# A change to a kernel

A Trainium2 kernel in Tile. Each change is traced through the code before it is run; then its result is given, and at the end why.

## The inputs

From the reference program:

~~~python
D_MODEL = 2048
BATCH = 1
SEQ = 256
DEPTH = 2
N_A = DEPTH // 2
N_B = DEPTH - N_A
MIX_W = D_MODEL
MEM_HEADS = 4
MEM_HEAD_DIM = 128
MEM_W = MEM_HEADS * MEM_HEAD_DIM
CHUNK = 128
G_HEADS = 12
G_DIM = 128
G_W = G_HEADS * G_DIM
MLA_HEADS = 12
NOPE_DIM = 128
ROPE_DIM = 64
V_DIM = 128
Q_RANK = 512
KV_RANK = 512
Q_BLOCK = 128
ROPE_THETA = 10000.0
D_FF = 5632
CONV_W = 3
EPS = 1e-6
kernel_name = "yoco_gmlp_mla_memxattn_convffn"
_drawn_inputs = setup_inputs
def setup_inputs(seed: int = 0) -> dict:
    key = jax.random.key(seed)
    ks = jax.random.split(key, 26)
    def nrm(k, shape, scale):
        return jax.random.normal(k, shape, jnp.float32) * scale
    def gain(k, shape):
        return 1.0 + 0.05 * jax.random.normal(k, shape, jnp.float32)
    D = D_MODEL
    return {
        "x": nrm(ks[0], (BATCH, SEQ, D), 1.0),
        "mem": nrm(ks[1], (BATCH, 256, D), 1.0),
        "positions": (jnp.arange(SEQ, dtype=jnp.int32)[None, :]
                      + jax.random.randint(ks[2], (BATCH, 1), 0, 1024, dtype=jnp.int32)),
        "g_mix": gain(ks[3], (DEPTH, D)),
        "g_ffn": gain(ks[4], (DEPTH, D)),
        "g_final": gain(ks[5], (D,)),
        "w_in_a": nrm(ks[6], (N_A, D, 2 * G_W + MEM_W), D ** -0.5),
        "g_v": gain(ks[7], (N_A, G_W)),
        "w_sp": nrm(ks[8], (N_A, G_HEADS, CHUNK, CHUNK), CHUNK ** -0.5),
        "b_sp": 1.0 + 0.1 * jax.random.normal(ks[9], (N_A, G_HEADS, CHUNK), jnp.float32),
        "g_kv": gain(ks[10], (D,)),
        "w_kv_a": nrm(ks[11], (D, KV_RANK + ROPE_DIM), D ** -0.5),
        "g_kv_lat": gain(ks[12], (KV_RANK,)),
        "w_in_b": nrm(ks[13], (N_B, D, Q_RANK + MEM_W), D ** -0.5),
        "g_q_lat": gain(ks[14], (N_B, Q_RANK)),
        "w_uq": nrm(ks[15], (N_B, Q_RANK, MLA_HEADS * (NOPE_DIM + ROPE_DIM)), Q_RANK ** -0.5),
        "w_uk": nrm(ks[16], (N_B, KV_RANK, MLA_HEADS, NOPE_DIM), KV_RANK ** -0.5),
        "w_uv": nrm(ks[17], (N_B, KV_RANK, MLA_HEADS, V_DIM), KV_RANK ** -0.5),
        "g_mem": gain(ks[18], (DEPTH, D)),
        "w_mem_kv": nrm(ks[19], (DEPTH, D, 2 * MEM_W), D ** -0.5),
        "w_out": nrm(ks[20], (DEPTH, MIX_W, D), MIX_W ** -0.5),
        "w_ffn_up": nrm(ks[21], (DEPTH, D, 2 * D_FF), D ** -0.5),
        "conv_w": nrm(ks[22], (DEPTH, CONV_W, 2 * D_FF), CONV_W ** -0.5),
        "conv_b": nrm(ks[23], (DEPTH, 2 * D_FF), 0.01),
        "w_ffn_down": nrm(ks[24], (DEPTH, D_FF, D), D_FF ** -0.5),
    }
def setup_inputs(seed=0):
    import zlib
    import numpy as np
    out = dict(_drawn_inputs(seed))
    spreads = {}
    factors = {'g_v': 3.061,
     'g_kv': 5.241,
     'g_kv_lat': 5.228,
     'g_q_lat': 8.0,
     'g_mem': 8.0,
     'conv_b': 6.249}
    for name, (base, spread) in spreads.items():
        noise = np.random.default_rng([zlib.crc32(name.encode()), seed]).standard_normal(out[name].shape)
        drawn = base * np.exp(spread * noise) if base else spread * noise
        out[name] = __import__('jax').numpy.asarray(drawn.astype(out[name].dtype))
    for name, factor in factors.items():
        out[name] = (out[name] * factor).astype(out[name].dtype)
    return out
~~~

## The kernel

This version passes the check below. Parts that the changes do not touch are left out, as marked.

~~~python
import math
from contextlib import ExitStack
import concourse.bass as bass
import concourse.tile as tile
from concourse import mybir
from concourse.masks import make_identity
F32 = mybir.dt.float32
F32R = mybir.dt.float32r
I32 = mybir.dt.int32
BF16 = mybir.dt.bfloat16
AF = mybir.ActivationFunctionType
ALU = mybir.AluOpType
AX = mybir.AxisListType
P = 128
D = 2048
S = 256
NB = D // P
GH = 12
GW = GH * 128
MH = 4
MW = 512
FF = 5632
FB = FF // P
QR = 512
KR = 512
ROPE = 64
HALF = ROPE // 2
THETA = 10000.0
EPS = 1e-6
FF_GROUPS = (4, 4, 3)
def exact_pieces(value, bits, count):
    pieces, rest = [], value
# ... lines 33 to 41 left out
def two_pi_pieces(scale, bits, count):
    from fractions import Fraction
    digits = Fraction(
        "6.283185307179586476925286766559005768394338798750211641949889184615632812572417997256069650684234136"
    ) * Fraction(scale)
    out = []
    rest = digits
    for _ in range(count):
        e = 0
        while Fraction(2) ** (e + 1) <= rest:
            e += 1
        while Fraction(2) ** e > rest:
            e -= 1
        q = Fraction(2) ** (e - bits + 1)
        p = (rest // q) * q
        out.append(float(p))
        rest -= p
    return out
class Kernel:
# ... lines 61 to 65 left out
        self.cp = pool("cp")
# ... lines 67 to 72 left out
    def psum(self, dt=F32):
        return self.ps.tile([P, 512], dt, tag="ps", name=self.uid("ps"))
    def tmp(self, pool, shape, tag, bufs=2, dt=F32):
        return pool.tile(shape, dt, tag=tag, name=self.uid(tag), bufs=bufs)
    def chunk(self, src, nk, ncol, gains=None, twice=False, heads=None):
# ... lines 78 to 110 left out
    def rows(self, w, c0, ncol):
        v = w.rearrange("(k p) c -> p k c", p=P)
        return lambda k, nk: v[:, k : k + nk, c0 : c0 + ncol]
# ... lines 114 to 121 left out
    def gemm_fm(self, src, kbs, nblk, rhs, evict, nk=2, gain=None, hooks={}):
        accs = [self.psum() for _ in range(nblk)]
        for c in range(0, len(kbs), nk):
            g = None if gain is None else [gain(kbs[c + i]) for i in range(nk)]
            hi, lo = self.chunk(src(kbs[c], nk), nk, nblk * P, g)
            for b in range(nblk):
                cols = slice(b * P, (b + 1) * P)
                for i in range(nk):
                    kk = c + i
                    self.mm_fm(accs[b], hi[:, i, cols], lo[:, i, cols], rhs(kbs[kk]), kk == 0, kk == len(kbs) - 1)
            for f in hooks.get(c // nk, ()):
                f()
        for b in range(nblk):
            evict(b, accs[b])
# ... lines 136 to 138 left out
        mm(acc, xh, wh, start=first, stop=False)
        mm(acc, xh, wl, start=False, stop=False)
        mm(acc, xl, wh, start=False, stop=last)
    def gemm_tm(self, src, nkb, ncol, lhs, evict, nk=2, gain=None, hooks={}):
        accs = [self.psum() for _ in range(2)]
        for c in range(0, nkb, nk):
            g = None if gain is None else [gain(c + i) for i in range(nk)]
            hi, lo = self.chunk(src(c, nk), nk, ncol, g)
            for tb in range(2):
                for i in range(nk):
                    k = c + i
                    self.mm_tm(accs[tb][:, :ncol], lhs(k), tb, hi[:, i, :], lo[:, i, :], k == 0, k == nkb - 1)
            for f in hooks.get(c // nk, ()):
                f()
        for tb in range(2):
            evict(tb, accs[tb])
    def join(self, acc, out=None):
# ... lines 156 to 158 left out
        self.nc.vector.tensor_tensor(o, acc[:, :S], cr, ALU.add)
        return o
    def split(self, hl, x):
        nc = self.nc
        nc.scalar.activation(hl[:, :S], x, AF.Copy)
        nc.vector.tensor_tensor(hl[:, S:], x, hl[:, :S].bitcast(F32), ALU.subtract)
    def split_gain(self, hl, x, g):
        nc = self.nc
        nc.scalar.activation(hl[:, :S], x, AF.Copy, scale=g)
        nc.vector.scalar_tensor_tensor(hl[:, S:], x, g, hl[:, :S].bitcast(F32), ALU.mult, ALU.subtract)
    def rstd(self, out, sums, n, pool, tag):
        nc = self.nc
        shape = list(sums.shape)
        v = self.tmp(pool, shape, tag + "v", 1)
        r = self.tmp(pool, shape, tag + "r", 1)
        q = self.tmp(pool, shape, tag + "q", 1)
        nc.vector.tensor_scalar(v, sums, 1.0 / n, EPS, ALU.mult, ALU.add)
        nc.scalar.activation(r, v, AF.Sqrt)
        nc.vector.reciprocal(r, r)
        nc.vector.tensor_tensor(q, r, r, ALU.mult)
        nc.vector.tensor_tensor(q, q, v, ALU.mult)
        nc.vector.tensor_scalar(q, q, -0.5, 1.5, ALU.mult, ALU.add)
        nc.vector.tensor_tensor(out, r, q, ALU.mult)
    def rstd_bc(self, out, ssum, n):
        acc = self.psum()
        self.nc.tensor.matmul(acc[:, :S], self.ones, ssum, start=True, stop=True)
        self.rstd(out, acc[:, :S], n, self.cp, "rb")
    def rstd_tok(self, out, ssum, n):
        acc = self.psum()
        for tb in range(2):
            self.nc.tensor.matmul(acc[:, 2 * tb : 2 * tb + 2], ssum[:, tb * P : (tb + 1) * P], self.ones[:, 0:2], start=True, stop=True)
        a = acc[:, 0:4].rearrange("p (a b) -> p a b", b=2)[:, :, 0]
        self.rstd(out, a, n, self.cp, "rt")
    def square_add(self, ssum, x, first, pool):
        nc = self.nc
        if first:
            nc.gpsimd.tensor_tensor(ssum, x, x, ALU.mult)
        else:
            q = self.tmp(pool, [P, S], "sq", 2)
            nc.gpsimd.tensor_tensor(q, x, x, ALU.mult)
            nc.gpsimd.tensor_tensor(ssum, ssum, q, ALU.add)
    def constants(self):
        nc, cp = self.nc, self.cp
        self.ident = cp.tile([P, P], F32, name="ident")
        make_identity(nc, self.ident)
        self.ones = cp.tile([P, P], F32, name="ones")
        nc.vector.memset(self.ones, 1.0)
        self.gT = cp.tile([P, 148], F32, name="gT")
        self.cT = cp.tile([P, 2, 4, FB * 2], F32, name="cT")
        self.g = {}
        self.ng = 0
    def masks(self):
        nc, cp = self.nc, self.cp
        self.keep = cp.tile([P, P], F32, name="keep")
        nc.gpsimd.memset(self.keep, 1.0)
        nc.gpsimd.affine_select(
            out=self.keep, in_=self.keep, compare_op=ALU.is_ge, fill=0.0, base=0, pattern=[[1, P]], channel_multiplier=-1
        )
        i4 = self.ident.rearrange("p (h a d) -> p h a d", h=2, a=2)
        self.swap = cp.tile([P, P], F32, name="swap")
        s4 = self.swap.rearrange("p (h a d) -> p h a d", h=2, a=2)
        for a in range(2):
            nc.gpsimd.tensor_copy(s4[:, :, a, :], i4[:, :, 1 - a, :])
# ... lines 222 to 228 stand in the diff
        )
        nc.vector.tensor_copy(self.maskb, m)
    def gains(self, names):
        nc, t = self.nc, self.t
        raw = self.tmp(self.gp, [P, P], "graw", 2)
        r = 0
        for name in names:
            src = t[name] if len(t[name].shape) == 1 else t[name].rearrange("l d -> (l d)")
            src = src.rearrange("(k p) -> k p", p=P)
            n = src.shape[0]
            nc.sync.dma_start(out=raw[r : r + n, :], in_=src)
            self.g[name] = self.ng + r
            r += n
        acc = self.psum()
        nc.tensor.transpose(acc[:, :r], raw[:r, :], self.ident[:r, :r])
        nc.vector.tensor_copy(self.gT[:, self.ng : self.ng + r], acc[:, :r])
        self.ng += r
    def conv_consts(self, l):
        nc, t = self.nc, self.t
        nf = 2 * FB
        acc = self.psum()
        for j in range(4):
            cr = self.tmp(self.gp, [nf, P], "craw", 4)
            src = t["conv_w"][l, j] if j < 3 else t["conv_b"][l]
            nc.sync.dma_start(out=cr, in_=src.rearrange("(k p) -> k p", p=P))
            nc.tensor.transpose(acc[:, j * nf : (j + 1) * nf], cr, self.ident[:nf, :nf])
        nc.vector.tensor_copy(self.cT[:, l], acc[:, : 4 * nf].rearrange("p (j k) -> p j k", j=4))
# ... lines 256 to 303 stand in the diff
            self.nc.sync.dma_start(out=tok[tb][:, c], in_=src[tb * P : (tb + 1) * P, c])
    def token_transpose(self, tok, h, put):
        for k in range(4 * h, 4 * h + 4, 2):
            acc = self.psum()
            for i in range(2):
                for tb in range(2):
                    self.nc.tensor.transpose(
# ... lines 311 to 327 stand in the diff
        for tb in range(2):
            dg = self.tmp(self.cp, [P, P], "diag", 2)
            nc.vector.tensor_scalar(dg, self.ident, r[:, tb : tb + 1], None, ALU.mult)
            nc.tensor.matmul(acc[:, tb * P : (tb + 1) * P], self.ones, dg, start=True, stop=True)
        nc.scalar.activation(out, acc[:, :S], AF.Copy)
    def start(self):
        nc, t, tc = self.nc, self.t, self.tc
        self.x = self.ap.tile([P, NB, S], F32, name="xT")
        self.xhl = self.ap.tile([P, NB, 512], F32R, tag="xhl", name=self.uid("xhl"))
        mhl = self.ap.tile([P, NB, 512], F32R, tag="big", name=self.uid("memhl"))
        self.kT = [pool.tile([P, MH, S], F32, name=self.uid("kT")) for pool in (self.mk, self.cp)]
        self.mv = [pool.tile([P, 2, MW], F32, name=self.uid("mv")) for pool in (self.mk, self.cp)]
        self.rt = self.cp.tile([P, 2], F32, name="rt0")
        self.rb = self.tmp(self.cp, [P, S], "rbc", 2)
        with tc.tile_pool(name="st", bufs=1) as st:
            self.gp = st
            mtok = [st.tile([P, D], F32, name=f"mtok{tb}") for tb in range(2)]
            xtok = [st.tile([P, D], F32, name=f"xtok{tb}") for tb in range(2)]
            mrt = st.tile([P, 2], F32, name="mrt")
            mrb = st.tile([P, S], F32, name="mrb")
            def put_mem(k, acc):
                a = acc.rearrange("p (k s) -> p k s", k=2)
                hi = mhl[:, k : k + 2, :S]
                nc.scalar.activation(hi, a, AF.Copy)
                nc.vector.tensor_tensor(mhl[:, k : k + 2, S:], a, hi.bitcast(F32), ALU.subtract)
            def put_x(k, acc):
                for i in range(2):
                    self.split_gain(self.xhl[:, k + i, :], acc[:, i * S : (i + 1) * S], self.gain("g_mix", k + i))
                nc.scalar.activation(self.x[:, k : k + 2, :], acc.rearrange("p (k s) -> p k s", k=2), AF.Copy)
            def mem_piece(h):
                return lambda: (self.token_load(t["mem"][0], mtok, h), self.token_transpose(mtok, h, put_mem))
            load = lambda h: lambda: self.token_load(t["x"][0], xtok, h)
            trans = lambda h: lambda: self.token_transpose(xtok, h, put_x)
            self.token_load(t["mem"][0], mtok, 0)
            self.gains(("g_mem",))
# ... lines 363 to 378 stand in the diff
                kT, v = self.kT[l], self.mv[l]
                def ek(b, acc):
                    nc.gpsimd.tensor_tensor(kT[:, b, :], self.join(acc), mrb, ALU.mult)
                def ev(tb, acc):
                    nc.scalar.activation(v[:, tb, :], acc, AF.Copy, scale=mrt[:, tb : tb + 1])
                m = lambda k: mhl[:, k, :]
                g = lambda k: self.gain("g_mem", l * NB + k)
                self.gemm_fm(self.rows(w, 0, MW), list(range(NB)), MH, m, ek, gain=g, hooks=hooks[2 * l])
                self.gemm_tm(self.rows(w, MW, MW), NB, MW, m, ev, gain=g, hooks=hooks[2 * l + 1])
    def memory_scores(self, l, h, q, pool):
        nc = self.nc
        acc = self.psum()
# ... lines 391 to 394 left out
        scale = 128 ** -0.5
        a3 = acc.rearrange("p (a m) -> p a m", a=2)
        mx = self.tmp(pool, [P, 2], "mx", 4)
        nc.vector.tensor_reduce(mx, a3, AX.X, ALU.max)
        nc.vector.tensor_scalar(mx, mx, -scale, None, ALU.mult)
        p = self.tmp(pool, [P, 2, S], "mp", 2)
        den = self.tmp(pool, [P, 2], "den", 4)
        for sb in range(2):
            nc.scalar.activation(
                p[:, sb, :], a3[:, sb, :], AF.Exp, bias=mx[:, sb : sb + 1], scale=scale, accum_out=den[:, sb : sb + 1]
            )
        nc.vector.reciprocal(den, den)
# ... lines 407 to 422 stand in the diff
        self.split(hl[:, GH + h, :], o[:, :S])
    def add_residual(self, j, acc):
        nc, x = self.nc, self.x
        nc.vector.tensor_tensor(x[:, j, :], acc[:, :S], x[:, j, :], ALU.add)
        nc.vector.tensor_tensor(x[:, j, :], acc[:, S:], x[:, j, :], ALU.add)
    def new_hl(self):
        self.xhl = self.ap.tile([P, NB, 512], F32R, tag="xhl", name=self.uid("xhl"))
        self.ssum = self.tmp(self.cp, [P, S], "ssum", 2)
    def next_operand(self, j, gain):
        x = self.x[:, j, :]
        if gain is None:
            self.split(self.xhl[:, j, :], x)
        else:
            self.split_gain(self.xhl[:, j, :], x, gain)
        self.square_add(self.ssum, x, j == 0, self.cp)
    def w_out(self, l, hl, order):
        self.new_hl()
        def group(g):
            def evict(b, acc):
                self.add_residual(4 * g + b, acc)
                self.next_operand(4 * g + b, self.gain("g_ffn", l * NB + 4 * g + b))
# ... lines 444 to 454 stand in the diff
            for part, ng in enumerate(FF_GROUPS):
                h = self.ap.tile([P, NB, 512], F32R, tag="big", name=self.uid("h"))
                def conv(b, acc):
                    a = self.tmp(fp, [P, S], "a", 2)
                    nc.gpsimd.tensor_tensor(a, self.join(acc), rb, ALU.mult)
                    c = self.tmp(fp, [P, S], "c", 3)
                    w = lambda j: self.cT[:, l, j, b : b + 1]
                    nc.scalar.activation(c, a, AF.Identity, scale=w(2), bias=w(3))
                    nc.vector.scalar_tensor_tensor(c[:, 1:], a[:, : S - 1], w(1), c[:, 1:], ALU.mult, ALU.add)
                    nc.vector.scalar_tensor_tensor(c[:, 2:], a[:, : S - 2], w(0), c[:, 2:], ALU.mult, ALU.add)
                    return c
                for g in range(g0, g0 + ng):
                    gate = self.tmp(fp, [P, 4, S], "gate", 2)
                    def eg(b, acc):
                        c = conv(4 * g + b, acc)
                        nc.scalar.activation(gate[:, b, :], c, AF.Silu)
                    def ev(b, acc):
                        c = conv(FB + 4 * g + b, acc)
                        hv = self.tmp(fp, [P, S], "hv", 2)
                        nc.vector.tensor_tensor(hv, gate[:, b, :], c, ALU.mult)
                        self.split(h[:, 4 * (g - g0) + b, :], hv)
                    ks = list(range(NB))
                    self.gemm_fm(self.rows(up, g * 512, 512), ks, 4, lambda k: xhl[:, k, :], eg, hooks=first if g == 0 else {})
                    self.gemm_fm(self.rows(up, FF + g * 512, 512), ks, 4, lambda k: xhl[:, k, :], ev)
                last = part == len(FF_GROUPS) - 1
                if last:
                    self.new_hl() if after is not None else None
                for j in range(4):
                    def ed(b, acc):
                        self.add_residual(4 * j + b, acc)
# ... lines 485 to 491 stand in the diff
        w, xhl, rt, rb = t["w_in_a"][0], self.xhl, self.rt, self.rb
        x = lambda k: xhl[:, k, :]
        ks = list(range(NB))
        with ExitStack() as ctx:
# ... lines 496 to 508 stand in the diff
            self.rstd(vr, vt, GW, self.cp, "rt")
            for tb in range(2):
                nc.vector.tensor_scalar(vn[:, tb, :], vn[:, tb, :], vr[:, tb : tb + 1], None, ALU.mult)
            qm = la.tile([P, MH, S], F32, name="qm")
            wT = la.tile([P, GH, P], F32, name="wT")
            bb = la.tile([P, GH, P], F32, name="bb")
            def spatial_weights():
                nc.sync.dma_start(out=bb, in_=t["b_sp"][0].rearrange("(o g) t -> o g t", o=1).to_broadcast([P, GH, P]))
                for g in range(0, GH, 4):
                    raw = self.wp.tile([P, 1024], F32, tag="raw", name=self.uid("raw"), bufs=5)
                    rv = raw[:, :512].rearrange("p (g s) -> p g s", g=4)
                    nc.sync.dma_start(out=rv, in_=t["w_sp"][0, g : g + 4].rearrange("g t s -> t g s"))
                    acc = self.psum()
                    for i in range(4):
                        nc.tensor.transpose(acc[:, i * P : (i + 1) * P], rv[:, i, :], self.ident)
                    for i in range(4):
                        nc.vector.tensor_tensor(wT[:, g + i, :], acc[:, i * P : (i + 1) * P], self.keep, ALU.mult)
            def gates(g0):
                for g in range(g0, g0 + 3):
                    acc = self.psum()
# ... lines 529 to 531 left out
                    for n in range(2):
                        nc.vector.scalar_tensor_tensor(
                            vn[:, n, cols], acc[:, n * P : (n + 1) * P], self.gain("g_v", g), bb[:, g, :], ALU.mult, ALU.add
                        )
            def eq(b, acc):
                nc.gpsimd.tensor_tensor(qm[:, b, :], self.join(acc), rb, ALU.mult)
            hooks = {1: [spatial_weights], **{4 + i: [lambda i=i: gates(3 * i)] for i in range(4)}}
            self.gemm_fm(self.rows(w, 2 * GW, MW), ks, MH, x, eq, hooks=hooks)
            hl = self.ap.tile([P, NB, 512], F32R, tag="big", name=self.uid("mainhl"))
# ... lines 541 to 546 stand in the diff
                    s = self.join(acc)
                    nc.gpsimd.tensor_tensor(s, s, rb, ALU.mult)
                    u = self.tmp(la, [P, S], "u", 2)
                    nc.scalar.activation(u, s, AF.Gelu)
                    u3 = u.rearrange("p (n t) -> p n t", n=2)
                    nc.vector.tensor_tensor(u3, u3, vn[:, :, g * P : (g + 1) * P], ALU.mult)
# ... lines 553 to 562 stand in the diff
        nc, t, tc = self.nc, self.t, self.tc
        xhl, ssum = self.xhl, self.ssum
        rb = self.tmp(self.cp, [P, S], "rbc", 2)
        w, wkv = t["w_in_b"][0], t["w_kv_a"]
        gm = lambda k: self.gain("g_mix", NB + k)
        gk = lambda k: self.gain("g_kv", k)
        ks = list(range(NB))
        x = lambda k: xhl[:, k, :]
        mm, tt = nc.tensor.matmul, nc.vector.tensor_tensor
        with tc.tile_pool(name="lb", bufs=1) as lb:
# ... lines 573 to 577 left out
            lt = ctx.enter_context(tc.tile_pool(name="lt", bufs=1))
            def latent(name):
                lat = lt.tile([P, 4, S], F32, name=name)
                sums = lt.tile([P, S], F32, name=name + "s")
                def evict(b, acc):
                    nc.gpsimd.tensor_tensor(lat[:, b, :], self.join(acc), rb, ALU.mult)
                    self.square_add(sums, lat[:, b, :], b == 0, self.cp)
                def finish(dst, n, gain):
                    r = self.tmp(lt, [P, S], "lr", 2)
                    self.rstd_bc(r, sums, n)
                    for b in range(4):
                        tt(lat[:, b, :], lat[:, b, :], r, ALU.mult)
                        self.split_gain(dst[:, b, :], lat[:, b, :], self.gain(gain, b))
                return evict, finish
            def rotate(dst, a):
                acc = self.psum()
                mm(acc[:, :S], self.swap, a, start=True, stop=True)
                m = self.tmp(lb, [P, S], "rm", 2)
                nc.gpsimd.tensor_tensor(m, a, self.cosT, ALU.mult)
                tt(dst, acc[:, :S], self.sinT, ALU.mult)
                nc.gpsimd.tensor_tensor(dst, dst, m, ALU.add)
            ek, fk = latent("ck")
            self.gemm_fm(self.rows(wkv, 0, KR), ks, 4, x, ek, gain=gk, hooks={1: [lambda: self.rstd_bc(rb, ssum, D)]})
            eq, fq = latent("ql")
            self.gemm_fm(self.rows(w, 0, QR), ks, 4, x, eq, gain=gm, hooks={4: [lambda: fk(chl, KR, "g_kv_lat")]})
            kr = lt.tile([P, S], F32, name="kr")
            acc = self.psum()
            for c in range(0, NB, 8):
                h, l = self.chunk(self.rows(wkv, KR, ROPE)(c, 8), 8, ROPE, [gk(c + i) for i in range(8)], twice=True)
                for i in range(8):
                    k = c + i
                    self.mm_fm(acc, h[:, i, :], l[:, i, :], x(k), k == 0, k == NB - 1)
            nc.gpsimd.tensor_tensor(kr, self.join(acc), rb, ALU.mult)
            def em(b, acc):
                nc.gpsimd.tensor_tensor(qm[:, b, :], self.join(acc), rb, ALU.mult)
            hooks = {2: [lambda: rotate(krT, kr)], 5: [lambda: fq(qhl, QR, "g_q_lat")]}
            self.gemm_fm(self.rows(w, QR, MW), ks, MH, x, em, gain=gm, hooks=hooks)
            hl = self.ap.tile([P, NB, 512], F32R, tag="big", name=self.uid("mainhl"))
            scratch = self.ap.tile([P, NB * 512], F32, tag="xhl", name="scratch")
            v = scratch[:, : 2 * GW].rearrange("p (a c) -> p a c", a=2)
            wuv = t["w_uv"][0].rearrange("r h v -> r (h v)")
            def values(c):
                def ev(tb, acc):
                    nc.scalar.activation(v[:, tb, c * 512 : (c + 1) * 512], acc, AF.Copy)
                self.gemm_tm(self.rows(wuv, c * 512, 512), 4, 512, lambda k: chl[:, k, :], ev)
            values(0)
            ctx.close()
            lp = ctx.enter_context(tc.tile_pool(name="lp", bufs=1))
            wuq = t["w_uq"][0]
            wuk = t["w_uk"][0].rearrange("r h n -> r (h n)")
            HD = 128 + ROPE
            scale = HD ** -0.5
            qn, qr, kn, pa, pm = {}, {}, {}, {}, {}
            def queries(pr):
                accs = [self.psum() for _ in range(3)]
                src = self.rows(wuq, pr * 2 * HD, 2 * HD)
                for c in range(0, 4, 2):
                    hi, lo = self.chunk(src(c, 2), 2, 2 * HD, heads=128)
                    for i in range(2):
                        k = c + i
                        for j, a in enumerate(accs):
                            cols = slice(j * P, (j + 1) * P)
                            self.mm_fm(a, hi[:, i, cols], lo[:, i, cols], qhl[:, k, :], k == 0, k == 3)
                qn[pr] = self.tmp(lp, [P, 3, S], "qn", 2)
                for j in (2, 0, 1):
                    self.join(accs[j], qn[pr][:, j, :])
            def keys(pr):
                kn[pr] = self.tmp(lp, [P, 2, S], "kn", 2)
                def ev(b, acc):
                    self.join(acc, kn[pr][:, b, :])
                self.gemm_fm(self.rows(wuk, pr * 256, 256), list(range(4)), 2, lambda k: chl[:, k, :], ev, nk=4)
            def rotary(pr):
                qr[pr] = self.tmp(lp, [P, S], "qr", 2)
                rotate(qr[pr], qn[pr][:, 2, :])
            def scores(h):
                pr, j = divmod(h, 2)
                rows = slice(j * ROPE, (j + 1) * ROPE)
                sc = self.psum()
                for qb in range(2):
                    n = P * (qb + 1)
                    o = sc[:, qb * P : qb * P + n]
                    q = slice(qb * P, (qb + 1) * P)
                    mm(o, qn[pr][:, j, q], kn[pr][:, j, :n], start=True, stop=False)
                    mm(o[:, qb * P :], self.identb, self.maskb, start=False, stop=False)
                    mm(o, qr[pr][rows, q], krT[rows, :n], start=False, stop=True)
                mx = self.tmp(lp, [P, 2], "mx", 4)
                den = self.tmp(lp, [P, 2], "den", 4)
                p = self.tmp(lp, [P, 3 * P], "p", 4)
                part = (slice(0, P), slice(P, 3 * P))
                for qb in range(2):
                    nc.vector.tensor_reduce(mx[:, qb : qb + 1], sc[:, part[qb]], AX.X, ALU.max)
                nc.vector.tensor_scalar(mx, mx, -scale, None, ALU.mult)
                for qb in range(2):
                    nc.scalar.activation(
                        p[:, part[qb]], sc[:, part[qb]], AF.Exp, bias=mx[:, qb : qb + 1], scale=scale, accum_out=den[:, qb : qb + 1]
                    )
                nc.vector.reciprocal(den, den)
# ... lines 675 to 687 stand in the diff
                mm(o[:, P:S], v[:, 0, cols], pT[:, P:S], start=True, stop=False)
                mm(o[:, P:S], v[:, 1, cols], pT[:, S : S + P], start=False, stop=True)
# ... lines 690 to 701 stand in the diff
                    values(i + 1)
                if i < n:
                    keys(i)
                elif i == n:
                    mscores(0)
                    mscores(1)
# ... lines 708 to 721 stand in the diff
            self.w_out(1, hl, list(range(NB)))
    def run(self):
        nc, tc, t = self.nc, self.tc, self.t
        self.constants()
# ... lines 726 to 747 stand in the diff
                for h in range(2):
                    c = slice(h * 1024, (h + 1) * 1024)
                    if h == 0:
                        nc.vector.tensor_scalar(y[tb][:, c], y[tb][:, c], rt[:, tb : tb + 1], None, ALU.mult)
                    else:
                        nc.scalar.activation(y[tb][:, c], y[tb][:, c], AF.Copy, scale=rt[:, tb : tb + 1])
                    nc.sync.dma_start(out=self.out[0, tb * P : (tb + 1) * P, c], in_=y[tb][:, c])
INV_FREQ = [float(1.0 / (THETA ** (2.0 * i / ROPE))) for i in range(HALF)]
_INS = [
    "x", "mem", "positions", "g_mix", "g_ffn", "g_final", "w_in_a", "g_v", "w_sp", "b_sp", "g_kv", "w_kv_a", "g_kv_lat",
    "w_in_b", "g_q_lat", "w_uq", "w_uk", "w_uv", "g_mem", "w_mem_kv", "w_out", "w_ffn_up", "conv_w", "conv_b", "w_ffn_down",
]
def kernel(**inputs):
# ... lines 761 to 769 left out
    out = nc.dram_tensor("out_y", (1, S, D), F32, kind="ExternalOutput").ap()
# ... lines 771 to 774 left out
~~~

## The check

Each version is built for the chip and then run in the instruction-level simulator with its race detector on. The run must end, and the outputs must be finite and agree with the reference within bounds. A version can fail by a data race, a semaphore race, a deadlock, NaN or inf, wrong values, a read of memory that it has not written, or a refusal by the build. The simulator fills memory that was never written with NaN and refuses most reads of bytes that still belong to an earlier tile. Tile gives a tile its slot at its first write; tiles of one tag take their slots in the order in which the code first writes them, while other ready work may be reordered; a deadlock over slots is found when the kernel is built.

## Change 1, to the kernel above

~~~diff
--- before.py
+++ after.py
@@ -222,7 +222,7 @@
         self.identb = cp.tile([P, P], BF16, name="identb")
         nc.vector.tensor_copy(self.identb, self.ident)
         self.maskb = cp.tile([P, P], BF16, name="maskb")
-        m = cp.tile([P, P], F32, name="mask")
+        m = self.gp.tile([P, P], F32, name="mask")
         nc.gpsimd.memset(m, 0.0)
         nc.gpsimd.affine_select(
             out=m, in_=m, compare_op=ALU.is_ge, fill=-1e30, base=0, pattern=[[-1, P]], channel_multiplier=1
@@ -256,48 +256,50 @@
     def gain(self, name, k):
         c = self.g[name] + k
         return self.gT[:, c : c + 1]
+    def rope_angles(self, rt):
+        nc, t = self.nc, self.t
+        pi = rt.tile([2, P], I32, name="pos_i")
+        nc.sync.dma_start(out=pi, in_=t["positions"].rearrange("b (a p) -> (b a) p", p=P))
+        pf = rt.tile([2, P], F32, name="pos_f")
+        nc.vector.tensor_copy(pf, pi)
+        acc = self.psum()
+        nc.tensor.transpose(acc[:, 0:2], pf, self.ident[:2, :2])
+        pos = rt.tile([P, 2], F32, name="pos")
+        nc.vector.tensor_copy(pos, acc[:, 0:2])
+        inv = rt.tile([P, HALF], F32, name="inv")
+        for i, v in enumerate(INV_FREQ):
+            nc.gpsimd.memset(inv[:, i : i + 1], v)
+        ang = rt.tile([P, 2, HALF], F32, name="ang")
+        for a in range(2):
+            nc.vector.tensor_scalar(ang[:, a, :], inv, pos[:, a : a + 1], None, ALU.mult)
+        k = rt.tile([P, 2, HALF], F32, name="turns")
+        magic = 12582912.0
+        for scale, pieces in ((4096.0, two_pi_pieces(4096, 7, 9)), (1.0, two_pi_pieces(1, 10, 5))):
+            nc.vector.tensor_scalar(k, ang, 1.0 / (2 * math.pi * scale), magic, ALU.mult, ALU.add)
+            nc.vector.tensor_scalar(k, k, magic, None, ALU.subtract)
+            for p in pieces:
+                nc.vector.scalar_tensor_tensor(ang, k, -p, ang, ALU.mult, ALU.add)
+        nc.vector.tensor_scalar(ang, ang, 3.1415925, -3.1415925, ALU.min, ALU.max)
+        cos = rt.tile([P, 2, 4, HALF], F32, name="cos")
+        sin = rt.tile([P, 2, 4, HALF], F32, name="sin")
+        nc.scalar.activation(sin[:, :, 1, :], ang, AF.Sin)
+        nc.scalar.activation(k, ang, AF.Sin, scale=0.5)
+        nc.vector.tensor_tensor(k, k, k, ALU.mult)
+        for j in range(4):
+            nc.vector.tensor_scalar(cos[:, :, j, :], k, -2.0, 1.0, ALU.mult, ALU.add)
+            if j != 1:
+                nc.vector.tensor_scalar(sin[:, :, j, :], sin[:, :, 1, :], 1.0 if j == 3 else -1.0, None, ALU.mult)
+        self.rope = cos, sin
     def rope_tables(self):
-        nc, cp, t = self.nc, self.cp, self.t
+        nc, cp = self.nc, self.cp
         self.cosT = cp.tile([P, S], F32, name="cosT")
         self.sinT = cp.tile([P, S], F32, name="sinT")
-        with self.tc.tile_pool(name="rt", bufs=1) as rt:
-            pi = rt.tile([2, P], I32, name="pos_i")
-            nc.sync.dma_start(out=pi, in_=t["positions"].rearrange("b (a p) -> (b a) p", p=P))
-            pf = rt.tile([2, P], F32, name="pos_f")
-            nc.vector.tensor_copy(pf, pi)
-            acc = self.psum()
-            nc.tensor.transpose(acc[:, 0:2], pf, self.ident[:2, :2])
-            pos = rt.tile([P, 2], F32, name="pos")
-            nc.vector.tensor_copy(pos, acc[:, 0:2])
-            inv = rt.tile([P, HALF], F32, name="inv")
-            for i, v in enumerate(INV_FREQ):
-                nc.gpsimd.memset(inv[:, i : i + 1], v)
-            ang = rt.tile([P, 2, HALF], F32, name="ang")
+        acc = self.psum()
+        for i, x in enumerate(self.rope):
             for a in range(2):
-                nc.vector.tensor_scalar(ang[:, a, :], inv, pos[:, a : a + 1], None, ALU.mult)
-            k = rt.tile([P, 2, HALF], F32, name="turns")
-            magic = 12582912.0
-            for scale, pieces in ((4096.0, two_pi_pieces(4096, 7, 9)), (1.0, two_pi_pieces(1, 10, 5))):
-                nc.vector.tensor_scalar(k, ang, 1.0 / (2 * math.pi * scale), magic, ALU.mult, ALU.add)
-                nc.vector.tensor_scalar(k, k, magic, None, ALU.subtract)
-                for p in pieces:
-                    nc.vector.scalar_tensor_tensor(ang, k, -p, ang, ALU.mult, ALU.add)
-            nc.vector.tensor_scalar(ang, ang, 3.1415925, -3.1415925, ALU.min, ALU.max)
-            cos = rt.tile([P, 2, 4, HALF], F32, name="cos")
-            sin = rt.tile([P, 2, 4, HALF], F32, name="sin")
-            nc.scalar.activation(sin[:, :, 1, :], ang, AF.Sin)
-            nc.scalar.activation(k, ang, AF.Sin, scale=0.5)
-            nc.vector.tensor_tensor(k, k, k, ALU.mult)
-            for j in range(4):
-                nc.vector.tensor_scalar(cos[:, :, j, :], k, -2.0, 1.0, ALU.mult, ALU.add)
-                if j != 1:
-                    nc.vector.tensor_scalar(sin[:, :, j, :], sin[:, :, 1, :], 1.0 if j == 3 else -1.0, None, ALU.mult)
-            acc = self.psum()
-            for i, x in enumerate((cos, sin)):
-                for a in range(2):
-                    nc.tensor.transpose(acc[:, i * S + a * P : i * S + (a + 1) * P], x[:, a].rearrange("p j d -> p (j d)"), self.ident)
-            nc.vector.tensor_copy(self.cosT, acc[:, :S])
-            nc.vector.tensor_copy(self.sinT, acc[:, S:])
+                nc.tensor.transpose(acc[:, i * S + a * P : i * S + (a + 1) * P], x[:, a].rearrange("p j d -> p (j d)"), self.ident)
+        nc.vector.tensor_copy(self.cosT, acc[:, :S])
+        nc.vector.tensor_copy(self.sinT, acc[:, S:])
     def token_load(self, src, tok, h):
         c = slice(h * 512, (h + 1) * 512)
         for tb in range(2):
@@ -311,17 +313,16 @@
                         acc[:, i * S + tb * P : i * S + (tb + 1) * P], tok[tb][:, (k + i) * P : (k + i + 1) * P], self.ident
                     )
             put(k, acc)
-    def token_rstd(self, tok, pool, rt, rb):
+    def token_rstd(self, tok, pool, rt):
         nc = self.nc
         sums = self.tmp(pool, [P, 2], "sums", 1)
         for tb in range(2):
             part = self.tmp(pool, [P, 4], "part", 2)
             for j in range(4):
-                junk = self.psum()
+                junk = self.tmp(pool, [P, 512], "junk", 2)
                 nc.scalar.activation(junk, tok[tb][:, j * 512 : (j + 1) * 512], AF.Square, accum_out=part[:, j : j + 1])
             nc.vector.tensor_reduce(sums[:, tb : tb + 1], part, AX.X, ALU.add)
         self.rstd(rt, sums, D, self.cp, "rt")
-        self.spread(rb, rt)
     def spread(self, out, r):
         nc = self.nc
         acc = self.psum()
@@ -363,16 +364,17 @@
             self.token_transpose(mtok, 0, put_mem)
             hooks = [
                 {
-                    0: [mem_piece(1)], 2: [mem_piece(2)], 4: [mem_piece(3)], 5: [self.masks],
-                    6: [lambda: self.gains(("g_mix", "g_ffn", "g_final", "g_kv"))],
-                    7: [lambda: self.token_rstd(mtok, st, mrt, mrb)],
+                    0: [mem_piece(1)], 2: [mem_piece(2)], 4: [mem_piece(3)],
+                    5: [lambda: self.token_rstd(mtok, st, mrt), lambda: self.gains(("g_mix", "g_ffn", "g_final", "g_kv"))],
+                    6: [self.masks],
+                    7: [lambda: self.spread(mrb, mrt)],
                 },
                 {
                     0: [load(0), load(1)], 1: [load(2), load(3)], 3: [trans(0)], 5: [trans(1)],
                     6: [lambda: self.gains(("g_v", "g_kv_lat", "g_q_lat"))],
                 },
-                {0: [trans(2)], 2: [trans(3)], 4: [lambda: self.token_rstd(xtok, st, self.rt, self.rb)]},
-                {2: [lambda: self.conv_consts(0)], 4: [lambda: self.conv_consts(1)]},
+                {0: [trans(2)], 2: [trans(3)], 4: [lambda: self.token_rstd(xtok, st, self.rt)]},
+                {1: [lambda: self.spread(self.rb, self.rt)], 2: [lambda: self.conv_consts(0)], 4: [lambda: self.conv_consts(1)]},
             ]
             for l in range(2):
                 w = t["w_mem_kv"][l]
@@ -407,16 +409,19 @@
         for sb in range(2):
             nc.gpsimd.tensor_scalar(p[:, sb, :], p[:, sb, :], den[:, sb : sb + 1], None, ALU.mult)
         return p
-    def memory_out(self, l, h, p, hl, pool):
-        nc, v = self.nc, self.mv[l]
+    def memory_turn(self, p, pool, bufs=2):
+        nc = self.nc
         acc = self.psum()
         for mb in range(2):
             for sb in range(2):
                 nc.tensor.transpose(
                     acc[:, mb * S + sb * P : mb * S + (sb + 1) * P], p[:, sb, mb * P : (mb + 1) * P], self.ident
                 )
-        pT = self.tmp(pool, [P, 512], "pT", 2)
+        pT = self.tmp(pool, [P, 512], "pT", bufs)
         nc.scalar.activation(pT, acc, AF.Copy)
+        return pT
+    def memory_out(self, l, h, pT, hl):
+        nc, v = self.nc, self.mv[l]
         o = self.psum()
         for mb in range(2):
             nc.tensor.matmul(o[:, :S], v[:, mb, h * P : (h + 1) * P], pT[:, mb * S : (mb + 1) * S], start=mb == 0, stop=mb == 1)
@@ -444,11 +449,11 @@
             self.gemm_fm(self.rows(self.t["w_out"][l], g * 512, 512), order, 4, lambda k: hl[:, k, :], evict)
         for g in range(4):
             group(g)
-    def ffn(self, l, after, hooks={}):
+    def ffn(self, l, after, later=lambda j: None):
         nc, t = self.nc, self.t
         rb = self.tmp(self.cp, [P, S], "rbc", 2)
         xhl, ssum = self.xhl, self.ssum
-        first = {1: [lambda: self.rstd_bc(rb, ssum, D)], **hooks}
+        first = {1: [lambda: self.rstd_bc(rb, ssum, D)]}
         up, down = t["w_ffn_up"][l], t["w_ffn_down"][l]
         with self.tc.tile_pool(name=self.uid("ff"), bufs=1) as fp:
             g0 = 0
@@ -485,7 +490,11 @@
                         if last:
                             (self.next_operand if after is None else after)(4 * j + b)
                     dn = down[g0 * 512 : (g0 + ng) * 512]
-                    self.gemm_fm(self.rows(dn, j * 512, 512), list(range(4 * ng)), 4, lambda k: h[:, k, :], ed)
+                    hooks = {1 + b: [lambda b=b: later(4 * j - 4 + b)] for b in range(4)} if last and j > 0 else {}
+                    self.gemm_fm(self.rows(dn, j * 512, 512), list(range(4 * ng)), 4, lambda k: h[:, k, :], ed, hooks=hooks)
+                if last:
+                    for b in range(4):
+                        later(12 + b)
                 g0 += ng
     def layer_a(self):
         nc, t, tc = self.nc, self.t, self.tc
@@ -496,13 +505,14 @@
             la = ctx.enter_context(tc.tile_pool(name="la", bufs=1))
             vn = la.tile([P, 2, GW], F32, name="vn")
             vs = la.tile([P, 2, 3], F32, name="vs")
+            zhooks = ({2: [lambda: self.rope_angles(la)]}, {4: [self.rope_tables]}, {})
             for c in range(3):
                 def evz(tb, acc):
                     cols = slice(c * 512, (c + 1) * 512)
                     nc.scalar.activation(vn[:, tb, cols], acc, AF.Gelu, scale=rt[:, tb : tb + 1])
-                    junk = self.psum()
+                    junk = self.tmp(la, [P, 512], "junk", 1)
                     nc.scalar.activation(junk, vn[:, tb, cols], AF.Square, accum_out=vs[:, tb, c : c + 1])
-                self.gemm_tm(self.rows(w, GW + c * 512, 512), NB, 512, x, evz)
+                self.gemm_tm(self.rows(w, GW + c * 512, 512), NB, 512, x, evz, hooks=zhooks[c])
             vt = la.tile([P, 2], F32, name="vt")
             vr = la.tile([P, 2], F32, name="vr")
             nc.vector.tensor_reduce(vt, vs, AX.X, ALU.add)
@@ -541,6 +551,8 @@
             p = {}
             def scores(h):
                 p[h] = self.memory_scores(0, h, qm[:, h, :], la)
+            def turn(h):
+                p[h] = self.memory_turn(p[h], la)
             for c in range(3):
                 def eu(b, acc):
                     g = 4 * c + b
@@ -553,10 +565,14 @@
                     self.split(hl[:, g, :], u)
                 hooks = {}
                 if c < 2:
-                    for i in range(2):
-                        h = 2 * c + i
-                        hooks[3 + i] = [lambda h=h: scores(h)]
-                        hooks[5 + i] = [lambda h=h: self.memory_out(0, h, p[h], hl, la)]
+                    h = 2 * c
+                    hooks = {
+                        2: [lambda h=h: scores(h)],
+                        3: [lambda h=h: scores(h + 1)],
+                        5: [lambda h=h: turn(h), lambda h=h: turn(h + 1)],
+                        6: [lambda h=h: self.memory_out(0, h, p[h], hl)],
+                        7: [lambda h=h: self.memory_out(0, h + 1, p[h + 1], hl)],
+                    }
                 self.gemm_fm(self.rows(w, c * 512, 512), ks, 4, x, eu, hooks=hooks)
             self.w_out(0, hl, [12, 13, 14, 15] + list(range(12)))
     def layer_b(self):
@@ -675,13 +691,16 @@
                 for qb in range(2):
                     nc.gpsimd.tensor_scalar(p[:, part[qb]], p[:, part[qb]], den[:, qb : qb + 1], None, ALU.mult)
                 pa[h] = p
-            def attend(h):
+            def turn(h):
                 p = pa.pop(h)
                 acc = self.psum()
                 for i in range(3):
                     nc.tensor.transpose(acc[:, i * P : (i + 1) * P], p[:, i * P : (i + 1) * P], self.ident)
-                pT = self.tmp(lp, [P, 512], "pT", 2)
+                pT = self.tmp(lp, [P, 512], "pT", 3)
                 nc.scalar.activation(pT[:, : 3 * P], acc[:, : 3 * P], AF.Copy)
+                pa[h] = pT
+            def attend(h):
+                pT = pa.pop(h)
                 o = self.psum()
                 cols = slice(h * P, (h + 1) * P)
                 mm(o[:, :P], v[:, 0, cols], pT[:, :P], start=True, stop=True)
@@ -690,12 +709,17 @@
                 self.split(hl[:, h, :], o[:, :S])
             def mscores(h):
                 pm[h] = self.memory_scores(1, h, qm[:, h, :], lp)
+            def mturn(h):
+                pm[h] = self.memory_turn(pm[h], lp, 3)
             def mout(h):
-                self.memory_out(1, h, pm.pop(h), hl, lp)
+                self.memory_out(1, h, pm.pop(h), hl)
             n = GH // 2
             for i in range(n + 2):
                 if i < n:
                     queries(i)
+                if i >= 2:
+                    turn(2 * i - 4)
+                    turn(2 * i - 3)
                 if 1 <= i <= n:
                     rotary(i - 1)
                 if i < 2:
@@ -708,14 +732,19 @@
                 else:
                     mscores(2)
                     mscores(3)
-                    mout(0)
+                if i >= 2:
+                    attend(2 * i - 4)
+                    attend(2 * i - 3)
                 if 1 <= i <= n:
                     scores(2 * i - 2)
                     scores(2 * i - 1)
-                if i >= 2:
-                    attend(2 * i - 4)
-                    attend(2 * i - 3)
-            mout(1)
+                if i == n:
+                    mturn(0)
+                    mturn(1)
+                    mout(0)
+                    mout(1)
+            mturn(2)
+            mturn(3)
             mout(2)
             mout(3)
             ctx.close()
@@ -726,22 +755,24 @@
         with tc.tile_pool(name="mk", bufs=1) as self.mk:
             self.start()
             self.layer_a()
-        self.ffn(0, lambda j: self.next_operand(j, None), {4: [self.rope_tables]})
+        self.ffn(0, lambda j: self.next_operand(j, None))
         self.layer_b()
         with tc.tile_pool(name="fin", bufs=1) as fin:
             y = [fin.tile([P, D], F32, name=f"y{tb}") for tb in range(2)]
             ssum = fin.tile([P, S], F32, name="fsum")
+            xg = {}
             def final(j):
                 x = self.x[:, j, :]
                 self.square_add(ssum, x, j == 0, self.cp)
-                xg = self.tmp(fin, [P, S], "xg", 2)
-                nc.scalar.activation(xg, x, AF.Copy, scale=self.gain("g_final", j))
+                xg[j] = self.tmp(fin, [P, S], "xg", 5)
+                nc.scalar.activation(xg[j], x, AF.Copy, scale=self.gain("g_final", j))
+            def turn(j):
                 acc = self.psum()
                 for tb in range(2):
-                    nc.tensor.transpose(acc[:, tb * P : (tb + 1) * P], xg[:, tb * P : (tb + 1) * P], self.ident)
+                    nc.tensor.transpose(acc[:, tb * P : (tb + 1) * P], xg[j][:, tb * P : (tb + 1) * P], self.ident)
                 for tb in range(2):
                     nc.scalar.activation(y[tb][:, j * P : (j + 1) * P], acc[:, tb * P : (tb + 1) * P], AF.Copy)
-            self.ffn(1, final)
+            self.ffn(1, final, turn)
             rt = fin.tile([P, 2], F32, name="frt")
             self.rstd_tok(rt, ssum, D)
             for tb in range(2):
~~~

### Trace

1. Hunks in order.
- `masks`: `m` goes from `cp` to `self.gp` ([P,P] F32, 512 B).
- `rope_tables` is split into `rope_angles(rt)` (small tiles, one PSUM tile, sets `self.rope`) and `rope_tables` (one PSUM tile, `cosT`, `sinT`).
- `token_rstd`: `junk` goes from PSUM to SBUF, 2 bufs; `spread` is dropped from it.
- `start` hooks: `token_rstd` to 5, `masks` to 6, `spread` as its own hook.
- `memory_out` is split into `memory_turn` (tag `pT`) and `memory_out`.
- `ffn`: `hooks` becomes `later`, called in the last part's down gemms.
- `layer_a`: `junk` in `la`, `zhooks`, new hook positions.
- `layer_b`: `turn`, `mturn`, `pT` with 3 bufs, reordered loop.
- `run`: `xg` with 5 bufs, `turn` passed to `ffn`.

2. Is `self.gp` set when `masks` runs? `start` runs `self.gp = st` first; `masks` is hook 6 of the first gemm, inside the `with`. The readers of `m` are `affine_select` and `nc.vector.tensor_copy(self.maskb, m)`, in the same function. Its other names, `keep`, `swap`, `identb` and `maskb`, are first read outside `masks` in `layer_a` and `layer_b`. `swap` reads `ident`, written in `constants()`. No early read.

3. Hook indices: 16 blocks with nk=2 give c // nk = 0..7, so 5, 6, 7 all fire. Does `token_rstd(mtok…)` at 5 read unloaded columns? Piece 0 loads before the gemm, pieces 1, 2, 3 at hooks 0, 2, 4. All 2048 columns are written first. `mrt` is written at 5, read by `spread(mrb, mrt)` at 7, and `mrb` is read only in `ek`, which `gemm_fm` calls after its chunk loop. For x: loads 0..3 sit at hooks 0 and 1 of the second gemm, `token_rstd` at 4 of the third, `spread(self.rb, self.rt)` at 1 of the fourth; `rb` is read in `layer_a`. The gains for `g_mix` at 5 precede `put_x` at hook 3 of the second gemm. Every value has its writer ahead of it.

4. Is the new `junk` legal? ScalarE writes F32 [P,512] to SBUF from an SBUF source with `accum_out` in SBUF. No reader exists, so in `la` with one buffer the next Square waits only for an earlier write on the same engine; Tile releases after that accessor. No slot cycle can form from it.

5. `rope_angles(la)` at chunk 2 of c=0. Its parameter `rt` is the pool `la`, not the statistics tile. Chain: `pi` by DMA, `pf` by cast, transpose with `ident[:2,:2]`, `pos`, `inv` (32 memsets cover HALF), `ang`, `k`, then `sin[:, :, 1, :]`. In the j loop, j=0 writes slice 0 from slice 1, j=1 skips, and j=2, 3 write the rest; `cos` gets all four. All 128 columns per `a` are written. `rope_tables` runs at chunk 4 of c=1, later in code, with `la` still open; the transposes fill acc columns 0..511 in four 128-column pieces, then two copies. `cosT` and `sinT` live in `cp` and are read by `rotate` in `layer_b`. The removed ffn hook has no other reader between. Names in `la` (`pos`, `ang`, `turns`, `cos`, `sin`, `inv`) do not repeat a printed `la` name.

6. `layer_a` memory heads. c=0: scores(0) at 2, scores(1) at 3, turns 0 and 1 at 5, outs at 6 and 7. `mp` has 2 slots: both are taken at 2 and 3 and read last at 5. c=1: scores(2) at 2 finds slot 0 free. `pT` has 2 slots: both taken at 5, freed at 6 and 7, retaken in c=1. `p[h]` is replaced by the pT before `memory_out(0, h, p[h], hl)`, whose arguments match the new signature. `qm` was evicted by the earlier gemm. PSUM: four accumulators are open, plus one tile per scores, turn or out, each freed by a copy or split that needs nothing later in the program. That gives no circular wait.

7. `layer_b` loop, n=6, i=0..7.
- i=1: queries(1), rotary(0), values(2), keys(1), scores(0), scores(1): `pa[0]`, `pa[1]` hold p.
- i=2: queries(2) takes the slot of qn[0], last read by scores(1); turn(0), turn(1) pop p and store pT; rotary(1); keys(2); attend(0), attend(1) pop pT; scores(2), scores(3).
- i=6: turn(8), turn(9), rotary(5), mscores(0), (1), attend(8), (9), scores(10), (11), mturn(0), (1), mout(0), (1).
- i=7: turn(10), turn(11), mscores(2), (3), attend(10), (11); after the loop mturn(2), (3), mout(2), (3).
Could three `pT` slots run out at i=6? Order 8, 9, m0, m1: m0 takes the third; m1 needs one freed, and attend(8) stands earlier. `mp` with 2: 0 and 1 are turned before mscores(2). `p` with 4: at most two live heads. `attend` reads pT up to S+P = 384 = 3*P, exactly what the copy wrote. values(1), (2) ran before attend(0), so `v` is full. Each dictionary pop meets its entry.

8. `ffn` `later`. The last part has ng=3, 12 blocks, nk=2, so chunks 0..5; hooks 1..4 all fire. Is j bound late in `lambda b=b: later(4 * j - 4 + b)`? The hook runs inside the gemm of the same j, before the loop advances: j=1 gives 0..3, j=3 gives 8..11, then 12..15 at the end. `ffn(0)` uses the default returning None. Each of the sixteen blocks is turned once.

9. `xg` with 5 slots: the j=0 evictions write xg[0..3]; turns 0..3 come at the j=1 hooks; the j=1 evictions write 4 (fifth slot) then 5, 6, 7 in the slots of 0, 1, 2, whose transposes precede. `later(4)` reads slot 4 at the j=2 hook. Final turns 12..15 follow ed(12..15). `y` is complete before the scaling loop. The transposes have their own PSUM tile beside four accumulators, and the previous group's four are freed by evictions already issued.

10. Space. Per partition `la` grows by 2 KiB junk plus about 3.7 KiB of rope tiles, `st` by about 4.5, `fin` by 3, `lp` by 2; `cp` shrinks by 0.5. Printed tiles put `la` near 42 KiB plus 8 of `mk`, and `lp` near 28 plus at least 23 of `lb`, so `la` rises to about the level `lp` already held, and the peak grows by roughly 1.5 KiB. `wp` and parts of `lb` are left out, so the total cannot be formed.

11. Ordering. Each cross-engine edge goes through a Tile tile. PSUM bank sharing falls inside a single tile, such as the two `pa` parts; the Trainium skill's PSUM page says two engines on one bank and quadrant collide, and the accesses here follow producers of the same tile, which Tile orders. Nothing in the diff writes a semaphore by hand.

12. Weighing: no fault was found. The riskiest new access is the `xg` reuse across groups, closed by hooks 1..4 all falling within six chunks; after it stands the unseen SBUF total. The forecast is a pass, with a build refusal for space as the main remaining risk.

Verdict before the run: it passes the check (chance of passing: 88 in 100).

### Result

The version passed the check.

## Why change 1 passed

A near version read memory that it had not written, or went out of bounds:

~~~text
RuntimeError: Attempt to read data for sbuf tensor mrb_96 (id: 24) accessed memory that's uninitialized
~~~

From that version to this one:

~~~diff
--- before.py
+++ after.py
@@ -365,10 +365,11 @@
             hooks = [
                 {
-                    0: [mem_piece(1)], 2: [mem_piece(2)], 4: [mem_piece(3)], 5: [self.masks],
-                    6: [lambda: self.token_rstd(mtok, st, mrt)],
-                    7: [lambda: self.gains(("g_mix", "g_ffn", "g_final", "g_kv"))],
+                    0: [mem_piece(1)], 2: [mem_piece(2)], 4: [mem_piece(3)],
+                    5: [lambda: self.token_rstd(mtok, st, mrt), lambda: self.gains(("g_mix", "g_ffn", "g_final", "g_kv"))],
+                    6: [self.masks],
+                    7: [lambda: self.spread(mrb, mrt)],
                 },
                 {
-                    0: [load(0), load(1)], 1: [lambda: self.spread(mrb, mrt), load(2), load(3)], 3: [trans(0)], 5: [trans(1)],
+                    0: [load(0), load(1)], 1: [load(2), load(3)], 3: [trans(0)], 5: [trans(1)],
                     6: [lambda: self.gains(("g_v", "g_kv_lat", "g_q_lat"))],
                 },
~~~

The place most easily broken is `mrb`. `token_rstd` no longer fills the broadcast tile; a separate `self.spread(mrb, mrt)` does. Its first reader is `ek`, which runs `nc.gpsimd.tensor_tensor(kT[:, b, :], self.join(acc), mrb, ALU.mult)`. `ek` is the `evict` of the first `gemm_fm`, called after that gemm's chunk loop.

In this version `spread` is hook 7 of the same gemm. Sixteen blocks at `nk=2` give hook indices 0 to 7, so it is traced inside the last trip, before any `evict`. `mrt` is written earlier, at hook 5.

The near version put `spread(mrb, mrt)` at hook 1 of the second list, `hooks[2 * l + 1]`, which belongs to the `gemm_tm` that follows. All four `ek` calls were then traced before the write. The message names `mrb_96` as read while uninitialized, which fits that order exactly.

The deciding rule comes from the code: hooks run in the chunk loop and `evict` after it. Tile tracks dependencies from traced accesses, so a reader traced before the writer gets no wait for it.

`self.rb` differs: its `spread` sits in the fourth gemm, and its printed readers come in `layer_a`, after `start`.

On a chip. No chip run of this version is shown, and a pass in the simulator leaves that open.

The trace in hindsight. Step 3 decided it: "`mrb` is read only in `ek`, which `gemm_fm` calls after its chunk loop". Step 12 ranked `xg` reuse as riskiest, though the near version broke at `mrb`.

Step 10 is false: "`la` near 42 KiB". Its printed large tiles sum to 38 KiB before the change and about 43.6 KiB after. With its own 8 KiB of `mk` and 23 of `lb`, the peak goes from about 49 to about 51.1 KiB net of `cp`, about 2.1 and not "roughly 1.5 KiB". The 23 for `lb` rested on left-out shapes.

Step 11 names a wrong example: `pa` holds SBUF tiles of the pool `lp`, and the PSUM tile with two parts is `sc`. Step 6 is loose where it says that each PSUM tile is "freed by a copy or split": the tile in `memory_scores` is last read by the `AF.Exp` activations, which also need nothing later.

The pass settles the space doubt.

To carry over. When a helper that filled two tiles is split and the second fill becomes its own hook, check that the hook belongs to the gemm whose `evict` first reads that tile, or an earlier one, and that its index is reached.
